# A change to a kernel

A Trainium2 kernel in Tile. Each change is traced through the code before it is run; then its result is given, and at the end why.

## The inputs

From the reference program:

~~~python
D_MODEL = 1024
BATCH = 1
SEQ = 256
DEPTH = 2
GRID_W = 64
CTX_LEN = 256
EPS = 1e-6
NEG_INF = -1e30
POOL_GROUPS = 4
POOL_GROUP_DIM = 128
POOL_DIM = POOL_GROUPS * POOL_GROUP_DIM
POOL_WINDOWS = (2, 4, 8, 16)
HEAD_DIM = 64
N_HEADS = 8
N_KV_HEADS = 2
GQA_GROUP = N_HEADS // N_KV_HEADS
Q_DIM = N_HEADS * HEAD_DIM
KV_DIM = N_KV_HEADS * HEAD_DIM
AB_IN_DIM = POOL_DIM + Q_DIM + 2 * KV_DIM
AB_OUT_DIM = POOL_DIM + Q_DIM
WINDOW = 128
BLOCK = 128
ROPE_THETA = 10000.0
GDN_HEADS = 8
GDN_HEAD_DIM = 128
GDN_DIM = GDN_HEADS * GDN_HEAD_DIM
CONV_K = 5
CHUNK = 64
GDN_IN_DIM = 4 * GDN_DIM + 4 * GDN_HEADS
D_FF = 2816
N_EXPERTS = 8
TOP_K = 2
D_EXPERT = 3584
kernel_name = 'hybrid_pool_swa_gdn_moe_dit'
_drawn_inputs = setup_inputs
def setup_inputs(seed: int = 0) -> dict:
    key = jax.random.key(seed)
    ks = jax.random.split(key, 40)
    f32 = jnp.float32
    D = D_MODEL
    def nrm(i, shape, scale):
        return jax.random.normal(ks[i], shape, f32) * scale
    def gain(i, n):
        return 1.0 + 0.05 * jax.random.normal(ks[i], (n,), f32)
    dt = jnp.exp(jax.random.uniform(ks[27], (2, GDN_HEADS), f32, minval=math.log(1e-3), maxval=math.log(1e-1)))
    dt_bias = dt + jnp.log(-jnp.expm1(-dt))
    return {
        'x': nrm(0, (BATCH, SEQ, D), 1.0),
        'c': nrm(1, (BATCH, D), 1.0),
        'ctx': nrm(2, (BATCH, CTX_LEN, D), 1.0),
        'c_ctx': nrm(3, (D,), 1.0),
        'l0_mod_w': nrm(4, (D, 6 * D), 0.5 * D ** -0.5),
        'l0_mod_b': nrm(5, (6 * D,), 0.02),
        'l0_mix_pre': gain(6, D),
        'l0_mix_post': gain(7, D),
        'l0_ffn_pre': gain(8, D),
        'l0_ffn_post': gain(9, D),
        'l0_w_in': nrm(10, (D, AB_IN_DIM), D ** -0.5),
        'l0_pool_w': nrm(11, (POOL_GROUPS, POOL_GROUP_DIM, POOL_GROUP_DIM), POOL_GROUP_DIM ** -0.5),
        'l0_pool_scale': gain(12, POOL_DIM),
        'l0_sinks': nrm(13, (N_HEADS,), 0.5),
        'l0_w_out': nrm(14, (AB_OUT_DIM, D), AB_OUT_DIM ** -0.5),
        'l0_ffn_w1': nrm(15, (D, D_FF), D ** -0.5),
        'l0_ffn_w3': nrm(16, (D, D_FF), D ** -0.5),
        'l0_ffn_w2': nrm(17, (D_FF, D), D_FF ** -0.5),
        'l1_mod_w': nrm(18, (D, 6 * D), 0.5 * D ** -0.5),
        'l1_mod_b': nrm(19, (6 * D,), 0.02),
        'l1_mix_pre': gain(20, D),
        'l1_mix_post': gain(21, D),
        'l1_ffn_pre': gain(22, D),
        'l1_ffn_post': gain(23, D),
        'l1_w_in': nrm(24, (D, GDN_IN_DIM), D ** -0.5),
        'l1_conv_w': nrm(25, (CONV_K, 3 * GDN_DIM), CONV_K ** -0.5),
        'l1_a_log': jnp.log(jax.random.uniform(ks[26], (2, GDN_HEADS), f32, minval=1.0, maxval=16.0)),
        'l1_dt_bias': dt_bias,
        'l1_out_norm': gain(28, GDN_HEAD_DIM),
        'l1_w_out': nrm(29, (GDN_DIM, D), GDN_DIM ** -0.5),
        'l1_router': nrm(30, (D, N_EXPERTS), D ** -0.5),
        'l1_moe_w1': nrm(31, (N_EXPERTS, D, D_EXPERT), D ** -0.5),
        'l1_moe_w3': nrm(32, (N_EXPERTS, D, D_EXPERT), D ** -0.5),
        'l1_moe_w2': nrm(33, (N_EXPERTS, D_EXPERT, D), D_EXPERT ** -0.5),
    }
def setup_inputs(seed=0):
    import zlib
    import numpy as np
    out = dict(_drawn_inputs(seed))
    spreads = {}
    factors = {'l0_sinks': 8.0, 'l1_mix_post': 2.87, 'l1_ffn_post': 4.36, 'l1_out_norm': 2.668}
    for name, (base, spread) in spreads.items():
        noise = np.random.default_rng([zlib.crc32(name.encode()), seed]).standard_normal(out[name].shape)
        drawn = base * np.exp(spread * noise) if base else spread * noise
        out[name] = jnp.asarray(drawn.astype(out[name].dtype))
    for name, factor in factors.items():
        out[name] = (out[name] * factor).astype(out[name].dtype)
    return out
~~~

## The kernel

This version passes the check below. Parts that the changes do not touch are left out, as marked.

~~~python
import math
from contextlib import ExitStack
import numpy as np
import concourse.bass as bass
import concourse.tile as tile
from concourse import mybir
from concourse._compat import with_exitstack
F32 = mybir.dt.float32
F32R = mybir.dt.float32r
I32 = mybir.dt.int32
AF = mybir.ActivationFunctionType
OP = mybir.AluOpType
AX = mybir.AxisListType
P = 128
D = 1024
KD = D // P
SEQ = 256
CTX = 256
T = SEQ + CTX
EPS = 1e-6
FFB = 22
NE = 8
FE = 3584
NCH = FE // 512
HD = 128
# ... lines 26 to 32 stand in the diff
    parts = {}
    parts["ident"] = np.eye(P)
    sel = np.zeros((P, 2, P))
    for r in range(2):
        sel[p % 32 == r, r, :] = 1.0
    parts["sel"] = sel.reshape(P, -1)
    parts["tri"] = (p[:, None] <= p[None, :]).astype(float)
    parts["trir"] = (p[:, None] >= p[None, :]).astype(float)
    parts["tris"] = (p[:, None] < p[None, :]).astype(float)
    parts["iota"] = np.broadcast_to(p[None, :], (P, P)).astype(float)
    parts["m16"] = ((p[:, None] % 32) // 16 == np.arange(32)[None, :] // 16).astype(float)
    parts["expand"] = np.repeat((p[:, None] // 16 == np.arange(8)[None, :]).astype(float), 16, 1)
    parts["m64"] = ((p[:, None] // 64 == p[None, :] // 64) & (p[:, None] // 16 != p[None, :] // 16)).astype(float)
    parts["id16"] = (p[:, None] % 16 == np.arange(16)[None, :]).astype(float)
    parts["ew"] = np.broadcast_to(np.arange(NE, 0, -1.0)[None, :], (P, NE))
    cols, at = [], 0
    for name, a in parts.items():
# ... lines 50 to 52 left out
        cols.append(a)
    return np.concatenate(cols, 1)
def _mixer_constants():
    half = 32
    inv = np.float32(10000.0) ** (-np.arange(0, half, 2, dtype=np.float32) / np.float32(half))
# ... lines 58 to 61 left out
    for p in range(P):
        d = p % 64
        f = d % 16
        ang = pos[d // 32] * inv[f]
# ... lines 66 to 72 left out
    for g, w in enumerate((2, 4, 8, 16)):
# ... lines 74 to 81 left out
def _layout(i):
# ... lines 83 to 85 left out
    o["ctx"] = a["ctx"][0]
    o["cT"] = np.stack([a["c"][0].reshape(KD, P).T, a["c_ctx"].reshape(KD, P).T], -1)
    for l in ("l0", "l1"):
        o[l + "_mod"] = a[l + "_mod_w"].reshape(2, 4, P, 12, 512).transpose(3, 0, 2, 1, 4).reshape(12, 2, P, 2048)
        o[l + "_modb"] = a[l + "_mod_b"].reshape(12, 512)
        o[l + "_pre"] = np.stack([a[l + "_mix_pre"].reshape(KD, P).T, a[l + "_ffn_pre"].reshape(KD, P).T], 1)
# ... lines 92 to 97 left out
    o["pool_s"] = a["l0_pool_scale"].reshape(4, P).T
# ... lines 99 to 105 left out
    blocks, taps = [], []
    for h0 in range(0, NH, 2):
        for c in (1, 2, 0, 3):
            for h in (h0, h0 + 1):
                at = c * NH * HD + h * HD
                blocks.append(w[:, at:at + HD].reshape(KD, P, HD).transpose(1, 0, 2))
                if c < 3:
                    taps.append(a["l1_conv_w"][:, at:at + HD].T)
    o["w_qkvz"] = np.stack(blocks, 0).reshape(4, 4, 2, P, 1024).transpose(0, 1, 3, 2, 4).reshape(4, 4, P, 2048)
# ... lines 115 to 118 left out
    o["out_norm"] = a["l1_out_norm"].reshape(HD, 1)
# ... lines 120 to 123 left out
    o["moe2"] = a["l1_moe_w2"].reshape(NE, NCH, 2, 2, P, D).transpose(0, 1, 2, 4, 3, 5).reshape(NE, NCH, 2, P, 2048)
    o["w_out1"] = a["l1_w_out"].reshape(4, 2, P, D).transpose(0, 2, 1, 3).reshape(4, P, 2048)
    return {k: np.ascontiguousarray(v) for k, v in o.items()}
class Ctx:
    pass
@with_exitstack
def trunk(ctx, tc, I, out, dbg=None, stop=None):
    nc = tc.nc
    dbg = dbg or {}
# ... lines 133 to 140 stand in the diff
    def psA():
        return pa.tile([P, 512], F32, tag="A", name="psA")
    def psB():
        return pb.tile([P, 512], F32, tag="B", name="psB")
    def f(ap):
        return ap.bitcast(F32)
    def dump(name, ap):
        if name in dbg:
            nc.sync.dma_start(dbg[name], ap)
# ... lines 150 to 161 left out
    for l in ("l0", "l1"):
# ... lines 163 to 166 left out
    for l in ("l0", "l1"):
        colm_ = cp.tile([P, 6, KD, 2], F32, name=f"colm_{l}")
        colm[l] = colm_
    def load(src, pool=None):
        t = (pool or rawp).tile([P, 2048], F32, tag="raw", name="raw")
        nc.sync.dma_start(t, src)
        return t
    def split_w(src, n=1024):
        hi = wp.tile([P, n], F32R, tag="whi", name="whi")
        lo = wp.tile([P, n], F32R, tag="wlo", name="wlo")
        S.activation(hi, src, AF.Copy)
        V.tensor_sub(lo, src, f(hi))
        return hi, lo
    def mm3(ps, ah, al, bh, bl, start, stop):
        TE.matmul(ps, ah, bh, start=start, stop=False)
        TE.matmul(ps, ah, bl, start=False, stop=False)
        TE.matmul(ps, al, bh, start=False, stop=stop)
# ... lines 184 to 186 left out
    S.activation(ce, cT, AF.Exp, scale=-1.0)
    V.tensor_scalar(ce, ce, 1.0, None, op0=OP.add)
# ... lines 189 to 192 left out
    def rstd_of(ss, n, scale):
        r = sp.tile([P, n], F32, tag=f"rstd{n}", name="rstd")
        S.activation(r, ss, AF.Ln, bias=eps, scale=scale)
        S.activation(r, r, AF.Exp, scale=-0.5)
        return r
    def prenorm_row(x_, w2):
        ss = sp.tile([P, 2], F32, tag="ss2", name="ss2")
        xn = []
        for i in range(2):
            xn_ = w2()
            S.activation(xn_, x_[:, i * 512:(i + 1) * 512], AF.Square, accum_out=ss[:, i:i + 1])
            xn.append(xn_)
        st = sp.tile([P, 1], F32, tag="ss", name="ss")
        V.tensor_add(st, ss[:, 0:1], ss[:, 1:2])
        r = rstd_of(st, 1, 1.0 / D)
        for i in range(2):
            V.tensor_scalar(xn[i], x_[:, i * 512:(i + 1) * 512], r, None, op0=OP.mult)
        return xn
    def to_hT(xns, streams, ab, hh, hl, w2, c0=0, keep=None):
        A, B = ab
        n = len(xns) * P
        for k in range(KD):
            ps = psA()
            for t, xn in enumerate(xns):
                TE.transpose(ps[:, t * P:(t + 1) * P], xn[k // 4][:, (k % 4) * P:(k % 4 + 1) * P], ident)
            hf = keep[:, k, :] if keep is not None else w2()[:, :n]
            for r, t0, nt in streams:
                cols = slice(t0 * P, (t0 + nt) * P)
                S.activation(hf[:, cols], ps[:, cols], AF.Identity, bias=B[:, k, r:r + 1], scale=A[:, k, r:r + 1])
            V.tensor_copy(hh[k][:, c0:c0 + n], hf)
            V.tensor_sub(hl[k][:, c0:c0 + n], hf, f(hh[k][:, c0:c0 + n]))
    def post_residual(x_, halves, grow, w2):
        ss = sp.tile([P, 2], F32, tag="ss2", name="ss2")
        tmps = []
        for i, ps in enumerate(halves):
            tmp = w2()
            S.activation(tmp, ps, AF.Square, accum_out=ss[:, i:i + 1])
            tmps.append(tmp)
        st = sp.tile([P, 1], F32, tag="ss", name="ss")
        V.tensor_add(st, ss[:, 0:1], ss[:, 1:2])
        r = rstd_of(st, 1, 1.0 / D)
        for i, ps in enumerate(halves):
            tmp = tmps[i]
            V.scalar_tensor_tensor(tmp, ps, r, grow[i], op0=OP.mult, op1=OP.mult)
# ... lines 237 to 239 left out
    for t in range(2):
        x_ = cp.tile([P, D], F32, name=f"x{t}")
        xt.append(x_)
    hp = ctx.enter_context(tc.tile_pool(name="hp", bufs=2))
    bts = []
    for i in range(2):
        bt_ = cp.tile([P, 512], F32, name=f"bt{i}")
        G.memset(bt_, 0.0)
        bts.append(bt_)
    glast = cp.tile([P, D], F32, name="glast")
    def hT_tiles(n=T):
        hi, lo = [], []
        for i in range(2):
            a_ = hp.tile([P, KD // 2, n], F32R, tag="hh", name="hh")
            b_ = hp.tile([P, KD // 2, n], F32R, tag="hl", name="hl")
# ... lines 255 to 260 left out
    l0 = ExitStack()
# ... lines 262 to 270 left out
    def w2():
        return wkp.tile([P, 512], F32, tag="w2", name="w2")
    def mod_chunk(l, j):
        vec, half = j // 2, j % 2
        raws = [load(I[l + "_mod"][j, s]) for s in range(2)]
        bt = bts[j % 2]
        nc.gpsimd.dma_start(bt[0:2, :], I[l + "_modb"][j:j + 1, :].to_broadcast([2, 512]))
        ps = psB()
        for k in range(KD):
            g = k % 4
            TE.matmul(ps[32 * g:32 * g + 32, :], cs[:, k, :], raws[k // 4][:, g * 512:(g + 1) * 512],
                      start=k < 4, stop=k >= 4, tile_position=(0, 32 * g))
        pt = w2()
        V.tensor_add(pt, ps, bt)
        if vec in (2, 5):
            post = w2()
            src = I[l + "_post"][vec // 3:vec // 3 + 1, half * 512:(half + 1) * 512]
            nc.gpsimd.dma_start(post, src.to_broadcast([P, 512]))
            for r in range(2 if l == "l0" else 1):
                key = (l, vec, r)
                dst = glast[:, half * 512:(half + 1) * 512] if key == ("l1", 5, 0) else w2()
                rows.setdefault(key, []).append(dst)
                ps2 = psB()
                TE.matmul(ps2, sel[:, r, :], pt, start=True, stop=True)
                V.tensor_mul(dst, ps2, post)
        else:
            ps2 = psB()
            for b in range(4):
                TE.transpose(ps2[:, b * P:(b + 1) * P], pt[:, b * P:(b + 1) * P], ident)
            v = ps2.rearrange("p (b j q) -> p b q j", b=4, j=4)[:, :, 0:2, :]
            V.tensor_reduce(colm[l][:, vec, half * 4:(half + 1) * 4, :], v, axis=AX.X, op=OP.add)
            if half == 1 and vec in (1, 4):
                A = cp.tile([P, KD, 2], F32, name=f"A_{l}{vec}")
                pre_b = pre[l][:, vec // 3, :, None].to_broadcast([P, KD, 2])
                V.scalar_tensor_tensor(A, colm[l][:, vec], 1.0, pre_b, op0=OP.add, op1=OP.mult)
                AB[l, vec // 3] = (A, colm[l][:, vec - 1])
    hh, hl = hT_tiles()
    with ExitStack() as mx:
# ... lines 309 to 327 left out
        qT = []
# ... lines 329 to 347 left out
                nx = mp.tile([P, 2, 272], F32, tag="us", name="us", bufs=2)
# ... lines 349 to 367 left out
        for s in range(5):
            raw = load(I["w_in"][s])
            for b in range(2):
                blk = 2 * s + b
                wh, wl = split_w(raw[:, b * 1024:(b + 1) * 1024])
# ... lines 373 to 380 left out
                elif blk == 8:
                    kT = rope(ps)
                else:
# ... lines 384 to 389 left out
                    for t2 in range(2):
                        vr = w2()
# ... lines 392 to 402 left out
        def attend(qt, kv):
# ... lines 404 to 435 left out
            for kt in range(nt):
# ... lines 437 to 442 left out
                else:
                    S.activation(pT, ps, AF.Copy)
                TE.matmul(pv, vrow[2 * (k0 // P + kt) + kv], pT, start=kt == 0, stop=kt == nt - 1)
            for hf_ in range(2):
                rr = slice(64 * hf_, 64 * hf_ + 64)
                src = pv[rr, :].rearrange("p (a b q) -> p a b q", a=2, b=2)[:, :, hf_, :]
                for a in range(2):
                    dh = ch[4 + 2 * kv + a][rr, qt * P:(qt + 1) * P]
                    S.activation(dh, src[:, a, :], AF.Copy)
                    V.tensor_sub(cl[4 + 2 * kv + a][rr, qt * P:(qt + 1) * P], src[:, a, :], f(dh))
        mods = [("l0", j) for j in (4, 5, 6, 7, 8, 9)]
        for qt in range(4):
            for kv in range(2):
# ... lines 456 to 458 left out
                if mods:
                    mod_chunk(*mods.pop(0))
        ys = {}
        for n in range(2):
            for t in range(4):
                ys[t, n] = psA() if n == 0 else psB()
            for s in range(2):
                raw = load(I["w_out"][n, s])
                for q in range(2):
                    wh, wl = split_w(raw[:, q * 1024:(q + 1) * 1024])
                    for kk in range(2):
                        k = 4 * s + 2 * q + kk
                        c = slice(kk * 512, (kk + 1) * 512)
                        for t in range(4):
                            tt = slice(t * P, (t + 1) * P)
                            mm3(ys[t, n], ch[k][:, tt], cl[k][:, tt], wh[:, c], wl[:, c], k == 0, k == KD - 1)
        for t in (2, 3, 0, 1):
            post_residual(xt[t], [ys[t, 0], ys[t, 1]], rows["l0", 2, 0 if t < 2 else 1], w2)
    for t in range(4):
        dump(f"xa{t}", xt[t])
    with ExitStack() as fx:
        fp = fx.enter_context(tc.tile_pool(name="fp", bufs=1))
# ... lines 481 to 484 left out
        to_hT([xns[t] for t in range(4)], [(0, 0, 2), (1, 2, 2)], AB["l0", 1], fh, fl, w2)
        gT = [[], []]
        mods = [("l0", 10), ("l0", 11)] + [("l1", j) for j in (0, 1, 2, 3, 6, 7, 8, 9)]
        for fb in range(FFB):
            raw = load(I["ffn13"][fb])
            ps = []
            for i in range(2):
                wh, wl = split_w(raw[:, i * 1024:(i + 1) * 1024])
                p_ = psA()
                for k in range(KD):
                    c = slice(k * P, (k + 1) * P)
                    mm3(p_, wh[:, c], wl[:, c], fh[k][:, :], fl[k][:, :], k == 0, k == KD - 1)
                ps.append(p_)
            sg = fp.tile([P, T], F32, tag="sg", name="sg", bufs=2)
            S.activation(sg, ps[0], AF.Silu)
            for half in range(2):
                if fb % 2 == 0:
                    gT[half].append(w2())
                hs = slice(half * SEQ, (half + 1) * SEQ)
                V.tensor_mul(gT[half][-1][:, (fb % 2) * SEQ:(fb % 2 + 1) * SEQ], sg[:, hs], ps[1][:, hs])
            if mods and fb % 2 == 1:
                mod_chunk(*mods.pop(0))
    def ffn_down(half):
        acc = {}
        for t in range(2):
            for n in range(2):
                acc[t, n] = psA()
        for s in range(FFB // 2):
# ... lines 513 to 515 left out
            S.activation(gh, gT[half][s], AF.Copy)
            V.tensor_sub(gl, gT[half][s], f(gh))
            for q in range(2):
                fb = 2 * s + q
                wh, wl = split_w(raw[:, q * 1024:(q + 1) * 1024])
                for t in range(2):
                    for n in range(2):
                        tt = slice(q * SEQ + t * P, q * SEQ + (t + 1) * P)
                        c = slice(n * 512, (n + 1) * 512)
                        mm3(acc[t, n], gh[:, tt], gl[:, tt], wh[:, c], wl[:, c], fb == 0, fb == FFB - 1)
            yield
        for t in range(2):
            post_residual(xt[2 * half + t], [acc[t, 0], acc[t, 1]], rows["l0", 5, half], w2)
    def stream_hT(half, ps_of):
        xns = [prenorm_row(xt[2 * half + t], w2) for t in range(2)]
        A, B = AB["l1", 0]
        hi = hp.tile([P, KD, SEQ], F32R, tag="hh", name="jh")
        lo = hp.tile([P, KD, SEQ], F32R, tag="hl", name="jl")
        for k2 in range(KD // 2):
            ps = ps_of()
            hf = w2()
            for j in range(2):
                k = 2 * k2 + j
                for t in range(2):
                    TE.transpose(ps[:, (2 * j + t) * P:(2 * j + t + 1) * P],
                                 xns[t][k // 4][:, (k % 4) * P:(k % 4 + 1) * P], ident)
                c = slice(j * SEQ, (j + 1) * SEQ)
                S.activation(hf[:, c], ps[:, c], AF.Identity, bias=B[:, k, half:half + 1], scale=A[:, k, half:half + 1])
            hs = hi[:, 2 * k2:2 * k2 + 2, :].rearrange("p k t -> p (k t)")
            S.activation(hs, hf, AF.Copy)
            V.tensor_sub(lo[:, 2 * k2:2 * k2 + 2, :].rearrange("p k t -> p (k t)"), hf, f(hs))
        return hi, lo
    for _ in ffn_down(1):
        pass
    hid = {1: stream_hT(1, psB)}
    l0.close()
# ... lines 552 to 562 stand in the diff
    nc.gpsimd.dma_start(alog.rearrange("p d t h -> p (d t h)"), I["a_log"].to_broadcast([P, 16]))
    dtb = lp.tile([P, 2, NH], F32, name="dtb")
    nc.gpsimd.dma_start(dtb.rearrange("p d h -> p (d h)"), I["dt_bias"].to_broadcast([P, 16]))
    onorm = lp.tile([P, 1], F32, name="onorm")
    nc.gpsimd.dma_start(onorm, I["out_norm"])
    V.tensor_scalar(onorm, onorm, 0.5, None, op0=OP.mult)
    mhalf = lp.tile([P, 16], F32, name="mhalf")
    V.memset(mhalf, -0.5)
    ones = lp.tile([P, P], F32, name="ones")
    V.memset(ones, 1.0)
    S.activation(alog, alog, AF.Exp)
    raw = rawp.tile([P, 2048], F32, tag="raw", name="raw")
    nc.sync.dma_start(raw[:, :256], I["w_ab"])
    abh = lp.tile([P, 256], F32R, name="abh")
    abl = lp.tile([P, 256], F32R, name="abl")
    S.activation(abh, raw[:, :256], AF.Copy)
# ... lines 579 to 583 left out
    def col(i):
        return slice(i * P, (i + 1) * P)
    def decays(half):
        jh, jl = hid[half]
        ps = psB()
        for k in range(KD):
            c = slice(k * 32, (k + 1) * 32)
            mm3(ps[0:32, 0:SEQ], abh[:, c], abl[:, c], jh[:, k, :], jl[:, k, :], k == 0, k == KD - 1)
        abT = w2()
        S.activation(abT[0:32, 0:SEQ], ps[0:32, 0:SEQ], AF.Copy)
        ps = psB()
        for t in range(2):
            TE.transpose(ps[:, t * 32:(t + 1) * 32], abT[0:32, col(t)], ident[0:32, 0:32])
        ab_ps = ps[:, 0:64].rearrange("p (t d c h) -> p d c t h", t=2, d=2, c=2)
        def small(name):
            return lp.tile([P, 2, 2, NH], F32, name=f"{name}{half}")
        ab2 = lp.tile([P, 2, 2, 2, NH], F32, tag="ab2", name="ab2")
        for d in range(2):
            V.tensor_add(ab2[:, d, 0], ab_ps[:, d, 0], dtb[:, d, None, :].to_broadcast([P, 2, NH]))
            V.tensor_copy(ab2[:, d, 1], ab_ps[:, d, 1])
        sgn = lp.tile([P, 2, 2, 2, NH], F32, tag="sgn", name="sgn")
        fl5 = lambda ap: ap.rearrange("p d c t h -> p (d c t h)")
        V.scalar_tensor_tensor(fl5(sgn), fl5(ab2), -1.0, fl5(ab2), op0=OP.mult, op1=OP.max)
        S.activation(sgn, sgn, AF.Exp, scale=-1.0)
        S.activation(sgn, sgn, AF.Ln, bias=1.0)
        gg = lp.tile([P, 2, 2, NH], F32, tag="gg", name="gg")
        lnb = lp.tile([P, 2, 2, NH], F32, tag="lnb", name="lnb")
        for d in range(2):
            V.scalar_tensor_tensor(gg[:, d], ab2[:, d, 0], 0.0, sgn[:, d, 0], op0=OP.max, op1=OP.add)
            V.scalar_tensor_tensor(lnb[:, d], ab2[:, d, 1], 0.0, sgn[:, d, 1], op0=OP.min, op1=OP.subtract)
            V.scalar_tensor_tensor(gg[:, d], gg[:, d], -1.0, alog[:, d].to_broadcast([P, 2, NH]),
                                   op0=OP.mult, op1=OP.mult)
        ps = psB()
# ... lines 617 to 620 left out
        g = Ctx()
        g.gam, g.nlb, g.cd, g.eg, g.neg_eg, g.bed = (small(n) for n in ("gam", "nlb", "cd", "eg", "neg_eg", "bed"))
        tot = lp.tile([P, 2, 2, NH], F32, tag="tot", name="tot")
# ... lines 624 to 627 left out
        V.tensor_scalar(g.neg_eg, g.eg, -1.0, None, op0=OP.mult)
        V.tensor_sub(g.nlb, g.gam, lnb)
        V.tensor_sub(g.bed, tot, g.nlb)
        S.activation(g.bed, g.bed, AF.Exp)
        return g
    def blocks(p_, c, half, ps_of):
        jh, jl = hid[half]
        raw = load(I["w_qkvz"][p_, c])
        ps = ps_of()
        for h in range(2):
            wh, wl = split_w(raw[:, h * 1024:(h + 1) * 1024])
# ... lines 639 to 648 stand in the diff
            S.activation(o[:, s], ps[:, s], AF.Copy, scale=convw[:, blk, 2:3])
            for j in (0, 1, 3, 4):
                sh = j - 2
# ... lines 652 to 667 stand in the diff
        G.tensor_tensor(ss, ss, mhalf[:, 0:4], op=OP.pow)
        V.tensor_tensor(dst.rearrange("p (t c) -> p t c", t=4), ps.rearrange("p (t c) -> p t c", t=4),
                        ss[:, :, None].to_broadcast([P, 4, HD]), op=OP.mult)
    def turned(src, ps_of):
        ps = ps_of()
        for i in range(4):
            TE.transpose(ps[:, col(i)], src[:, col(i)], ident)
# ... lines 675 to 699 stand in the diff
            TE.matmul(ps[:, col(i)], lhsT(i), rhs(i), start=True, stop=True)
        return ps
    def ht(h, t):
        return col(2 * h + t)
    dh = lambda ap: ap.rearrange("p (d s) -> p d s", d=2)
    def scores(u):
        g = decay[u.half]
        h0 = 2 * u.p
        u.P, u.QK = [], []
        for t in range(2):
            e = w2()
            ps = psB()
            for i in range(4):
                d, h = i // 2, i % 2
                TE.transpose(ps[:, col(i)], g.gam[:, d, t, h0 + h:h0 + h + 1].to_broadcast([P, P]), ident)
            for i in range(4):
# ... lines 716 to 726 stand in the diff
                    s = slice(256 * d, 256 * d + 256)
                    G.affine_select(dst[:, s].rearrange("p (h i) -> p h i", h=2),
                                    e[:, s].rearrange("p (h i) -> p h i", h=2), pattern=[[0, 2], [sg, P]],
                                    compare_op=op, fill=0.0, base=0, channel_multiplier=-sg)
# ... lines 731 to 741 stand in the diff
        N = 2 * n
        Pc = w2()[:, :N * 32].rearrange("p (n d h c) -> p n d h c", d=2, h=2, c=32)
        Pcf = Pc.rearrange("p n d h c -> p (n d h) c")
        for j, u in enumerate(us):
            for t in range(2):
                for q in range(4):
                    r = slice(32 * q, 32 * q + 32)
                    V.tensor_copy(Pcf[r, 8 * j + 4 * t:8 * j + 4 * t + 4, :],
                                  u.P[t][r, :].rearrange("p (s i) -> p s i", s=4)[:, :, 32 * q:32 * q + 32])
        V.tensor_mul(Pcf, Pcf, m16[:, None, :].to_broadcast([P, N, 32]))
        X = w2()
        Y = w2()
        half = lambda a, i: a[:, i * 256:i * 256 + N * 16].rearrange("p (n d s) -> p n d s", d=2, s=32)
        flat = lambda a, i: a[:, i * 256:i * 256 + N * 16].rearrange("p (n c) -> p n c", c=16)
        sh = lambda a, i: a[:, i * 256:i * 256 + N * 16].rearrange("p (n d h c) -> p n d h c", d=2, h=2, c=16)
        V.tensor_add(sh(X, 1)[:, :, 0, :, ::-1], Pc[:, :, 0, :, 0:16], Pc[:, :, 0, :, 16:32])
        V.tensor_add(sh(X, 0)[:, :, 1], Pc[:, :, 1, :, 0:16], Pc[:, :, 1, :, 16:32])
        V.stream_shuffle(half(X, 0)[:, :, 0], half(X, 1)[:, :, 0], rev16)
        V.tensor_copy(flat(Y, 0), id16[:, None, :].to_broadcast([P, N, 16]))
        Pd, Yc, Bc = flat(X, 0), flat(Y, 0), flat(Y, 1)
        for s in range(15):
            m = s + 1
# ... lines 764 to 775 stand in the diff
            G.tensor_tensor(Ye[:, d * 256:d * 256 + 256].rearrange("p (s b c) -> p s b c", s=2, b=8), src,
# ... lines 777 to 795 stand in the diff
        a, b = slice(0, 64), slice(64, 128)
        s4 = lambda ap: ap.rearrange("p (s i) -> p s i", s=4)
# ... lines 798 to 803 stand in the diff
            TE.matmul(ps[o, i * P:i * P + 64], Pt[r, i, o], s4(X2)[r, i, r], start=True, stop=True)
# ... lines 805 to 824 stand in the diff
            tt = (step, 1 - step)
            tile_ = lambda i: (i % 2, tt[i // 2])
            if st is None:
# ... lines 828 to 851 stand in the diff
                    src = ps5[:, 256 * d:256 * d + 256]
                    if step == 0:
                        S.activation(ot, src, AF.Copy)
                    else:
                        V.tensor_add(ot, ot, src)
                    for h in range(2):
                        V.scalar_tensor_tensor(ot[:, col(h)], ps4[:, col(2 * d + h)], g.eg[:, d, tt[d], h0 + h:h0 + h + 1],
                                               ot[:, col(h)], op0=OP.mult, op1=OP.add)
            if not last:
                ps3 = mm_heads(lambda i: u.kr[:, ht(*tile_(i))], lambda i: vs[:, col(i)])
                sn = w2()
                if st is None:
                    S.activation(sn, ps3, AF.Copy)
                else:
                    for i in range(4):
                        h, t = tile_(i)
# ... lines 868 to 924 stand in the diff
            acc[t, n] = psA()
    for s in range(4):
        raw = load(I["w_out1"][s])
        for q in range(2):
            k = 2 * s + q
            wh, wl = split_w(raw[:, q * 1024:(q + 1) * 1024])
# ... lines 931 to 937 stand in the diff
        dump(f"xc{t}", xt[t])
    l1.close()
    if stop == "l1":
        return
    wk.close()
    mo = ctx.enter_context(tc.tile_pool(name="mo", bufs=1))
    rw2 = ctx.enter_context(tc.tile_pool(name="rw2", bufs=2))
    tm = ctx.enter_context(tc.tile_pool(name="tm", bufs=4))
# ... lines 946 to 949 left out
    A1, B1 = AB["l1", 1]
# ... lines 951 to 953 left out
    for t in range(2):
        xn = prenorm_row(xt[t], m2)
        xns.append(xn)
        for i in range(2):
            s = slice(i * 512, (i + 1) * 512)
            S.activation(xnh[:, t, s], xn[i], AF.Copy)
            V.tensor_sub(xnl[:, t, s], xn[i], f(xnh[:, t, s]))
    lg_ps = psB()
    for k in range(KD):
        ps = psA()
        for t in range(2):
            TE.transpose(ps[:, col(t)], xns[t][k // 4][:, (k % 4) * P:(k % 4 + 1) * P], ident)
        hf = mo.tile([P, SEQ], F32, tag="hf", name="hf", bufs=2)
        S.activation(hf, ps[:, :SEQ], AF.Identity, bias=B1[:, k, 0:1], scale=A1[:, k, 0:1])
# ... lines 968 to 970 left out
    ps = psB()
# ... lines 972 to 975 left out
    ewb = C("ew")[:, None, :].to_broadcast([P, 2, NE])
    ohs, vals = [], []
    cur = lg
    for r in range(2):
        v_ = mo.tile([P, 2], F32, name=f"v{r}")
        V.tensor_reduce(v_, cur, axis=AX.X, op=OP.max)
        eq = mo.tile([P, 2, NE], F32, name=f"eq{r}")
        V.tensor_tensor(eq, cur, v_[:, :, None].to_broadcast([P, 2, NE]), op=OP.is_equal)
        V.tensor_mul(eq, eq, ewb)
        w_ = mo.tile([P, 2], F32, name=f"w{r}")
        V.tensor_reduce(w_, eq, axis=AX.X, op=OP.max)
        V.tensor_tensor(eq, eq, w_[:, :, None].to_broadcast([P, 2, NE]), op=OP.is_equal)
        ohs.append(eq)
        vals.append(v_)
        if r == 0:
            nx = mo.tile([P, 2, NE], F32, name="lg2")
            keep = mo.tile([P, 2, NE], F32, name="keep")
            V.tensor_scalar(keep, eq, -1.0, 1.0, op0=OP.mult, op1=OP.add)
            V.tensor_mul(nx, lg, keep)
            V.scalar_tensor_tensor(nx, eq, -3e38, nx, op0=OP.mult, op1=OP.add)
# ... lines 996 to 1000 left out
    V.tensor_scalar(g1, e2, 1.0, None, op0=OP.add)
# ... lines 1002 to 1006 left out
    V.tensor_mul(comb, ohs[0], g1[:, :, None].to_broadcast([P, 2, NE]))
    V.tensor_mul(ohs[1], ohs[1], e2[:, :, None].to_broadcast([P, 2, NE]))
# ... lines 1009 to 1011 left out
    ps = psB()
# ... lines 1013 to 1018 left out
    V.scalar_tensor_tensor(pos, picked, -4096.0, ps[:, 0:2 * NE].rearrange("p (t e) -> p t e", t=2),
                           op0=OP.mult, op1=OP.add)
    V.tensor_scalar(pos, pos, 4096.0, None, op0=OP.add)
    most = mo.tile([P, 1], F32, name="most")
    V.tensor_reduce(most, ps[:, 2 * NE:3 * NE], axis=AX.X, op=OP.max)
# ... lines 1024 to 1028 left out
    for t in range(2):
        y_ = mo.tile([P, D], F32, name=f"yacc{t}")
        G.memset(y_, 0.0)
        yacc.append(y_)
    iota = C("iota")
    def route(cols, base):
        n = len(cols)
        oh = mo.tile([P, 2, 2, P], F32R, tag="oh", name="oh", bufs=2)
        width = P if base else CAP
        if n < 2 or width < P:
            V.tensor_scalar(oh.rearrange("p t e s -> p (t e s)"), cst[:, 0:4 * P], 0.0, None, op0=OP.mult)
        for i, c in enumerate(cols):
            for t in range(2):
                V.tensor_scalar(oh[:, t, i, :width], iota[:, :width], float(base), c(pos, t), op0=OP.add, op1=OP.is_equal)
        xh = hp.tile([P, KD, 2, P], F32R, tag="hh", name="xh")
        xl = hp.tile([P, KD, 2, P], F32R, tag="hl", name="xl")
        for k in range(KD):
            ps = psB()
# ... lines 1047 to 1050 left out
            hf = mo.tile([P, SEQ], F32, tag="hf", name="hf", bufs=2)
# ... lines 1052 to 1055 left out
        ps = psB()
# ... lines 1057 to 1066 left out
    def expert(w, i, routed, gain):
        xh, xl, oT = routed
        y = [psB(), psB()]
        for c in range(NCH):
            h1, h3 = psA(), psA()
            for kh in range(2):
                raw1 = slab(w("moe1", c, kh))
                raw3 = slab(w("moe3", c, kh))
                for q in range(2):
                    for raw_, ps in ((raw1, h1), (raw3, h3)):
                        wh, wl = split_w(raw_[:, q * 1024:(q + 1) * 1024])
# ... lines 1078 to 1091 left out
            for fh_ in range(2):
                raw_ = slab(w("moe2", c, fh_))
                for q in range(2):
                    b = 2 * fh_ + q
                    wh, wl = split_w(raw_[:, q * 1024:(q + 1) * 1024])
# ... lines 1097 to 1100 left out
        yh_ = mo.tile([P, D], F32R, tag="yh", name="yh_", bufs=1)
        yl_ = mo.tile([P, D], F32R, tag="yl", name="yl_", bufs=1)
# ... lines 1103 to 1115 left out
    for p_ in range(NE // 2):
# ... lines 1117 to 1146 left out
~~~

## The check

Each version is built for the chip and then run in the instruction-level simulator with its race detector on. The run must end, and the outputs must be finite and agree with the reference within bounds. A version can fail by a data race, a semaphore race, a deadlock, NaN or inf, wrong values, a read of memory that it has not written, or a refusal by the build. The simulator fills memory that was never written with NaN and refuses most reads of bytes that still belong to an earlier tile. Tile gives a tile its slot at its first write; tiles of one tag take their slots in the order in which the code first writes them, while other ready work may be reordered; a deadlock over slots is found when the kernel is built.

## Change 1, to the kernel above

~~~diff
--- before.py
+++ after.py
@@ -26,7 +26,8 @@
 NH = 8
 BIG = 1e30
 CAP = 128
-NW = 28
+NW = 32
+NU = 11
 _CONST_COLS = {}
 def _constants():
     p = np.arange(P)
@@ -133,8 +134,8 @@
     V, S, G, TE = nc.vector, nc.scalar, nc.gpsimd, nc.tensor
     PSUM = bass.MemoryType.PSUM
     cp = ctx.enter_context(tc.tile_pool(name="cp", bufs=1))
-    rawp = ctx.enter_context(tc.tile_pool(name="rawp", bufs=4))
-    wp = ctx.enter_context(tc.tile_pool(name="wp", bufs=4))
+    rawp = ctx.enter_context(tc.tile_pool(name="rawp", bufs=3))
+    wp = ctx.enter_context(tc.tile_pool(name="wp", bufs=3))
     sp = ctx.enter_context(tc.tile_pool(name="sp", bufs=4))
     pa = ctx.enter_context(tc.tile_pool(name="pa", bufs=4, space=PSUM))
     pb = ctx.enter_context(tc.tile_pool(name="pb", bufs=4, space=PSUM))
@@ -552,11 +553,24 @@
     if stop == "l0":
         return
     down = ffn_down(0)
-    def fill(n):
-        for _ in range(n):
-            next(down, None)
+    def weave(main, steps, *others):
+        done = [0] * len(others)
+        for i, _ in enumerate(main):
+            for j, (g_, n) in enumerate(others):
+                while done[j] * steps < n * (i + 1):
+                    done[j] += 1
+                    next(g_, None)
+                    yield
+            yield
+    def run(*gens):
+        for g_ in gens:
+            for _ in g_:
+                pass
     l1 = ExitStack()
     lp = l1.enter_context(tc.tile_pool(name="lp", bufs=1))
+    up = l1.enter_context(tc.tile_pool(name="up", bufs=NU))
+    def u2():
+        return up.tile([P, 512], F32, tag="u2", name="u2")
     convw = lp.tile([P, 24, 5], F32, name="convw")
     nc.gpsimd.dma_start(convw, I["conv"])
     alog = lp.tile([P, 2, 1, NH], F32, name="alog")
@@ -639,10 +653,11 @@
             for k in range(KD):
                 s = slice(k * P, (k + 1) * P)
                 mm3(ps[:, h * SEQ:(h + 1) * SEQ], wh[:, s], wl[:, s], jh[:, k, :], jl[:, k, :], k == 0, k == KD - 1)
-        return ps
+            yield ps
     def conv_rows(p_, c, half, ps_of):
-        ps = blocks(p_, c, half, ps_of)
-        o = w2()
+        for ps in blocks(p_, c, half, ps_of):
+            yield
+        o = u2()
         for h in range(2):
             s = slice(h * SEQ, (h + 1) * SEQ)
             blk = 6 * p_ + 2 * c + h
@@ -652,16 +667,17 @@
                 a, b = h * SEQ + max(0, -sh), (h + 1) * SEQ - max(0, sh)
                 V.scalar_tensor_tensor(o[:, a:b], ps[:, a + sh:b + sh], convw[:, blk, j:j + 1], o[:, a:b],
                                        op0=OP.mult, op1=OP.add)
-        th = w2()
+            yield
+        th = u2()
         S.activation(th, o, AF.Tanh, scale=0.5)
         V.scalar_tensor_tensor(o, th, 1.0, o, op0=OP.add, op1=OP.mult)
         ps = ps_of()
         for i in range(4):
             TE.transpose(ps[:, col(i)], o[:, col(i)], ident)
-        return ps
+        yield ps
     def unit_rows(ps, dst, scale):
         ss = sp.tile([P, 4], F32, tag="ss4", name="ss4")
-        sq = w2()
+        sq = u2()
         S.activation(sq, ps, AF.Square)
         V.tensor_reduce(ss, sq.rearrange("p (t c) -> p t c", t=4), axis=AX.X, op=OP.add)
         V.tensor_scalar(ss, ss, 4.0 * EPS, scale, op0=OP.add, op1=OP.mult)
@@ -675,25 +691,38 @@
         dst = w2()
         S.activation(dst, ps, AF.Copy)
         return dst
-    def project(p_, half, ps_of):
-        u = Ctx()
-        u.p, u.half = p_, half
-        u.kr = w2()
-        unit_rows(conv_rows(p_, 0, half, ps_of), u.kr, 1.0)
-        u.kT = turned(u.kr, ps_of)
-        ps = conv_rows(p_, 1, half, ps_of)
-        u.vr = w2()
-        S.activation(u.vr, ps, AF.Copy, scale=0.5)
+    def project(us, half, ps_of):
+        for u in us:
+            for ps in conv_rows(u.p, 0, half, ps_of):
+                yield
+            u.kr = w2()
+            unit_rows(ps, u.kr, 1.0)
+            yield
+            u.kT = turned(u.kr, ps_of)
+            yield
+        for u in us:
+            for ps in conv_rows(u.p, 1, half, ps_of):
+                yield
+            u.vr = w2()
+            S.activation(u.vr, ps, AF.Copy, scale=0.5)
+            yield
+            if half == 0:
+                for ps in conv_rows(u.p, 2, half, ps_of):
+                    yield
+                q_ = u2()
+                unit_rows(ps, q_, float(HD))
+                yield
+                u.qT = turned(q_, ps_of)
+                yield
         if half == 0:
-            q_ = w2()
-            unit_rows(conv_rows(p_, 2, half, ps_of), q_, float(HD))
-            u.qT = turned(q_, ps_of)
-            ps = blocks(p_, 3, half, ps_of)
-            th = w2()
-            S.activation(th, ps, AF.Tanh, scale=0.5)
-            u.gate = w2()
-            V.scalar_tensor_tensor(u.gate, th, 1.0, ps, op0=OP.add, op1=OP.mult)
-        return u
+            for u in us:
+                for ps in blocks(u.p, 3, half, ps_of):
+                    yield
+                th = u2()
+                S.activation(th, ps, AF.Tanh, scale=0.5)
+                u.gate = w2()
+                V.scalar_tensor_tensor(u.gate, th, 1.0, ps, op0=OP.add, op1=OP.mult)
+                yield
     def mm_heads(lhsT, rhs):
         ps = psB()
         for i in range(4):
@@ -716,11 +745,6 @@
                 d, h = i // 2, i % 2
                 S.activation(e[:, col(i)], ps[:, col(i)], AF.Relu, bias=g.nlb[:, d, t, h0 + h:h0 + h + 1], scale=-1.0)
             S.activation(e, e, AF.Exp, scale=-1.0)
-            kk = psB()
-            for h in range(2):
-                TE.matmul(kk[:, col(h)], u.kT[:, ht(h, t)], u.kT[:, ht(h, t)], start=True, stop=True)
-                if u.half == 0:
-                    TE.matmul(kk[:, col(2 + h)], u.kT[:, ht(h, t)], u.qT[:, ht(h, t)], start=True, stop=True)
             def masked(dst, op):
                 for d in range(2):
                     sg = 1 - 2 * d
@@ -731,11 +755,22 @@
             if u.half == 0:
                 qk = w2()
                 masked(qk, OP.is_ge)
-                V.tensor_mul(dh(qk), dh(qk), kk[:, None, 256:512].to_broadcast([P, 2, 256]))
                 u.QK.append(qk)
             masked(e, OP.is_gt)
+            u.P.append(e)
+            yield
+            kk = psB()
+            for h in range(2):
+                TE.matmul(kk[:, col(h)], u.kT[:, ht(h, t)], u.kT[:, ht(h, t)], start=True, stop=True)
             V.tensor_mul(dh(e), dh(e), kk[:, None, 0:256].to_broadcast([P, 2, 256]))
-            u.P.append(e)
+            yield
+    def read_scores(u):
+        for t in range(2):
+            kk = psB()
+            for h in range(2):
+                TE.matmul(kk[:, col(h)], u.kT[:, ht(h, t)], u.qT[:, ht(h, t)], start=True, stop=True)
+            V.tensor_mul(dh(u.QK[t]), dh(u.QK[t]), kk[:, None, 0:256].to_broadcast([P, 2, 256]))
+            yield
     rev16 = [16 * (i // 16) + 15 - i % 16 for i in range(32)]
     def eliminate(us):
         n = 4 * len(us)
@@ -764,12 +799,14 @@
             V.stream_shuffle(Bc[:, :, 0:m], Yc[:, :, 0:m], [16 * (i // 16) + s for i in range(32)])
             V.tensor_mul(Bc[:, :, 0:m], Bc[:, :, 0:m], Pd[:, :, s:s + 1].to_broadcast([P, N, m]))
             V.tensor_sub(Yc[:, :, 0:m], Yc[:, :, 0:m], Bc[:, :, 0:m])
+            if s % 3 == 2:
+                yield
         V.stream_shuffle(half(Y, 1)[:, :, 0], half(Y, 0)[:, :, 0], rev16)
         for j, u in enumerate(us):
             u.Y = [(sh(Y, 1)[:, 2 * j + t, 0], sh(Y, 0)[:, 2 * j + t, 1]) for t in range(2)]
     def inverse(u, t):
         Pt = u.P[t].rearrange("p (s i) -> p s i", s=4)
-        Ye = w2()
+        Ye = u2()
         for d in range(2):
             src = u.Y[t][d]
             src = (src[:, :, ::-1] if d == 0 else src)[:, :, None, :].to_broadcast([P, 2, 8, 16])
@@ -777,19 +814,23 @@
                             expand[:, None, :, :].to_broadcast([P, 2, 8, 16]), op=OP.mult)
         Po = w2()
         G.tensor_tensor(Po.rearrange("p (s i) -> p s i", s=4), Pt, m64[:, None, :].to_broadcast([P, 4, P]), op=OP.mult)
+        yield
         ps = psB()
         for i in range(4):
             TE.transpose(ps[:, col(i)], Ye[:, col(i)], ident)
-        X = w2()
+        X = u2()
         S.activation(X, ps, AF.Copy)
+        yield
         ps = mm_heads(lambda i: Po[:, col(i)], lambda i: X[:, col(i)])
         Gs = X
         S.activation(Gs, ps, AF.Copy)
         H = Ye
         for it in range(3):
+            yield
             ps = mm_heads(lambda i: Gs[:, col(i)], lambda i: H[:, col(i)])
-            H = Po if it % 2 == 0 else w2()
+            H = Po if it % 2 == 0 else u2()
             V.tensor_sub(H, Ye, ps)
+        yield
         ps = psB()
         for i in range(4):
             TE.transpose(ps[:, col(i)], H[:, col(i)], ident)
@@ -798,6 +839,7 @@
         X2 = Gs
         S.activation(s4(X2)[a, 0:2, 0:64], s4(ps)[a, 0:2, 0:64], AF.Copy)
         S.activation(s4(X2)[b, 2:4, 64:128], s4(ps)[b, 2:4, 64:128], AF.Copy)
+        yield
         ps = psB()
         for i in range(4):
             r, o = (a, b) if i < 2 else (b, a)
@@ -805,20 +847,22 @@
         G2 = Ye
         S.activation(s4(G2)[b, 0:2, 0:64], s4(ps)[b, 0:2, 0:64], AF.Copy, scale=-1.0)
         S.activation(s4(G2)[a, 2:4, 0:64], s4(ps)[a, 2:4, 0:64], AF.Copy, scale=-1.0)
+        yield
         ps = psB()
         for i in range(4):
             r, o = (a, b) if i < 2 else (b, a)
             TE.matmul(ps[r, i * P:i * P + 64], G2[o, i * P:i * P + 64], s4(H)[o, i, o], start=True, stop=True)
         V.tensor_copy(s4(H)[a, 0:2, b], s4(ps)[a, 0:2, 0:64])
         V.tensor_copy(s4(H)[b, 2:4, a], s4(ps)[b, 2:4, 0:64])
-        return H
+        u.T[t] = H
+        yield
     state = {}
     def scan(u):
         g = decay[u.half]
         h0 = 2 * u.p
         lat = u.half == 0
         st = state.get(u.p)
-        Ti = [inverse(u, t) for t in range(2)]
+        Ti = u.T
         if lat:
             u.o = [w2() for _ in range(2)]
         for step in range(2):
@@ -828,24 +872,27 @@
                 rv = lambda i: u.vr[:, ht(*tile_(i))]
             else:
                 ps = mm_heads(lambda i: u.kT[:, ht(*tile_(i))], lambda i: st[:, col(i)])
-                r = w2()
+                r = u2()
                 for i in range(4):
                     h, t = tile_(i)
                     V.scalar_tensor_tensor(r[:, col(i)], ps[:, col(i)], g.neg_eg[:, i // 2, t, h0 + h:h0 + h + 1],
                                            u.vr[:, ht(h, t)], op0=OP.mult, op1=OP.add)
                 rv = lambda i: r[:, col(i)]
+                yield
             ps = mm_heads(lambda i: Ti[tile_(i)[1]][:, col(i)], rv)
             last = lat and step == 1
             if not last:
-                vs = w2()
+                vs = u2()
                 for d in range(2):
                     s = slice(256 * d, 256 * d + 256)
                     V.tensor_tensor(vs[:, s].rearrange("p (h c) -> p h c", h=2), ps[:, s].rearrange("p (h c) -> p h c", h=2),
                                     g.bed[:, d, tt[d], h0:h0 + 2, None].to_broadcast([P, 2, HD]), op=OP.mult)
+            yield
             if lat:
-                y = w2()
+                y = u2()
                 S.activation(y, ps, AF.Copy)
                 ps4 = mm_heads(lambda i: u.qT[:, ht(*tile_(i))], lambda i: st[:, col(i)])
+                yield
                 ps5 = mm_heads(lambda i: u.QK[tt[i // 2]][:, col(i)], lambda i: y[:, col(i)])
                 for d in range(2):
                     ot = u.o[tt[d]][:, 0:256]
@@ -868,57 +915,84 @@
                         V.scalar_tensor_tensor(sn[:, col(i)], st[:, col(i)], g.cd[:, i // 2, t, h0 + h:h0 + h + 1],
                                                ps3[:, col(i)], op0=OP.mult, op1=OP.add)
                 st = sn
+            yield
         state[u.p] = st
-    yh = lp.tile([P, KD, SEQ], F32R, name="yh")
-    yl = lp.tile([P, KD, SEQ], F32R, name="yl")
+    yhl = []
     def gated(u):
         ss = sp.tile([P, 4], F32, tag="ss4", name="ss4")
-        sq = w2()
+        sq = u2()
         for t in range(2):
             S.activation(sq[:, t * 256:t * 256 + 256], u.o[t][:, 0:256], AF.Square)
         V.tensor_reduce(ss, sq.rearrange("p (t c) -> p t c", t=4), axis=AX.X, op=OP.add)
         V.tensor_scalar(ss, ss, 1.0 / HD, EPS, op0=OP.mult, op1=OP.add)
         G.tensor_tensor(ss, ss, mhalf[:, 0:4], op=OP.pow)
-        on = w2()
+        if not yhl:
+            yhl.append(hp.tile([P, KD, SEQ], F32R, tag="hh", name="yh"))
+            yhl.append(hp.tile([P, KD, SEQ], F32R, tag="hl", name="yl"))
+        yh, yl = yhl
+        yield
+        on = u2()
         ps = psB()
         for t in range(2):
             for h in range(2):
                 i = 2 * t + h
                 S.activation(on[:, col(i)], u.o[t][:, col(h)], AF.Copy, scale=ss[:, i:i + 1])
                 TE.transpose(ps[:, ht(h, t)], on[:, col(i)], ident)
-        y = w2()
+        y = u2()
         V.scalar_tensor_tensor(y, ps, onorm, u.gate, op0=OP.mult, op1=OP.mult)
         hs = yh[:, 2 * u.p:2 * u.p + 2, :].rearrange("p k t -> p (k t)")
         S.activation(hs, y, AF.Copy)
         V.tensor_sub(yl[:, 2 * u.p:2 * u.p + 2, :].rearrange("p k t -> p (k t)"), y, f(hs))
+        yield
+    def chain(us):
+        for u in us:
+            yield from scores(u)
+        yield from eliminate(us)
+        a, b = us
+        def inv(u):
+            u.T = {}
+            for _ in zip(inverse(u, 0), inverse(u, 1)):
+                yield
+        def rest(u):
+            if u.half == 0:
+                yield from read_scores(u)
+            yield from scan(u)
+            if u.half == 0:
+                yield from gated(u)
+        yield from inv(a)
+        yield from weave(inv(b), 10, (rest(a), 10))
+        yield from rest(b)
+    def quad(i, half):
+        us = []
+        for p_ in (2 * i, 2 * i + 1):
+            u = Ctx()
+            u.p, u.half = p_, half
+            us.append(u)
+        return us
+    def prepare():
+        yield from down
+        hid[0] = stream_hT(0, psA)
+        yield
+        decay[0] = decays(0)
+        yield
+    def gates():
+        for m in (4, 5, 10, 11):
+            mod_chunk("l1", m)
+            yield
     decay = {1: decays(1)}
-    us = []
-    for p_ in range(4):
-        us.append(project(p_, 1, psB))
-        fill(1)
-        scores(us[-1])
-        if p_ % 2:
-            eliminate(us[-2:])
-            fill(1)
-            for u in us[-2:]:
-                scan(u)
-                fill(1)
-    fill(99)
-    hid[0] = stream_hT(0, psA)
+    q0, q1 = quad(0, 1), quad(1, 1)
+    run(weave(project(q0, 1, psB), 20, (down, 2)))
+    run(weave(chain(q0), 40, (project(q1, 1, psB), 26), (down, 4)))
+    prep = prepare()
+    run(weave(chain(q1), 30, (prep, 8)), prep)
     for t in range(4):
         dump(f"xb{t}", xt[t])
-    decay[0] = decays(0)
-    us = []
-    mods = [("l1", j) for j in (4, 5, 10, 11)]
-    for p_ in range(4):
-        us.append(project(p_, 0, psA))
-        scores(us[-1])
-        if p_ % 2:
-            eliminate(us[-2:])
-            for u in us[-2:]:
-                scan(u)
-                gated(u)
-                mod_chunk(*mods.pop(0))
+    l0, l1_ = quad(0, 0), quad(1, 0)
+    run(project(l0, 0, psA))
+    second = project(l1_, 0, psA)
+    run(weave(chain(l0), 50, (second, 60)), second)
+    gt = gates()
+    run(weave(chain(l1_), 50, (gt, 4)), gt)
     acc = {}
     for t in range(2):
         for n in range(2):
@@ -931,7 +1005,7 @@
             for t in range(2):
                 for n in range(2):
                     c = slice(n * 512, (n + 1) * 512)
-                    mm3(acc[t, n], yh[:, k, col(t)], yl[:, k, col(t)], wh[:, c], wl[:, c], k == 0, k == KD - 1)
+                    mm3(acc[t, n], yhl[0][:, k, col(t)], yhl[1][:, k, col(t)], wh[:, c], wl[:, c], k == 0, k == KD - 1)
     for t in range(2):
         post_residual(xt[t], [acc[t, 0], acc[t, 1]], rows["l1", 2, 0], w2)
     for t in range(2):
~~~

### Trace

1. The diff in order.
- `NW` 28 to 32, new `NU = 11`. `rawp` and `wp` go from 4 to 3 bufs.
- `fill` is replaced by `weave` and `run`. A new pool `up` has tag `u2`.
- `blocks`, `conv_rows` and `project` become generators; their temporaries move to `u2`.
- `scores` splits off `read_scores`, whose `kk` is another psB tile.
- `eliminate`, `inverse` and `scan` become generators, and `inverse` stores `u.T[t]`.
- `yh`/`yl` move from `lp` to `hp` tags `hh`/`hl`, made lazily in `gated`.
- `chain`, `quad`, `prepare` and `gates` schedule everything. The output matmul reads `yhl`.

2. Space. One `w2` or `u2` tile is 2 KiB per partition. In the l1 phase `w2` grows 8 KiB and `u2` adds 22. `rawp` gives back 8, `wp` 8 (two tags of 4 KiB) and `yh`/`yl` 16. The net is -2 KiB, and the l0 phase shrinks by 8. Growth is negative, so no further sum is needed.

3. Do 3 raw slots suffice? `mod_chunk` holds 2. `blocks` holds one across its first yield while `down` holds one, which makes 2. The gates run only beside `chain(l1_)`, which loads nothing. The loads of `slab` are left out. `split_w` tiles are never held across a yield, so one `whi` and one `wlo` are live in the printed users.

4. `hp` slots. Each of `hh`/`hl` has 2 slots of 8 KiB. `hid[1]` holds one and `hid[0]` the other. `yh` is first written inside `chain(l0)`, after every half-1 projection and `decays(1)` have read `hid[1]`, so its slot can be had. The bytes under `yh` are therefore old `jh` bytes wherever `yh` is not written.

5. PSUM. `down` holds the 4 psA slots until its `post_residual`. `prepare` uses `yield from down` before `stream_hT(0, psA)`, so that order holds. On psB, project holds 1 across yields, the scan holds 1, and the inverse evacuates before each yield. One new allocation makes 3 of 4. Half 0 projects on psA, with 1 held.

6. Trip counts of `inverse`. Yields come after `Po` (1), after `X` (2), three in the `it` loop (5), after the loop (6), after `X2` (7), after `G2` (8), and after `u.T[t] = H` (9). Does `zip(inverse(u, 0), inverse(u, 1))` leave `u.T[1]` unset? No: on the ninth pair both generators have executed `u.T[t] = H`. `inv` yields 9 times.

7. `weave(inv(b), 10, (rest(a), 10))`. The inner test is `while done[j] * steps < n * (i + 1)`, that is `done*10 < 10*(i+1)`. At i=0 done becomes 1, at i=4 it is 5, and at i=8, the last trip of `inv(b)`, it is 9. Then the `for` over `main` ends, and nothing drains the others. So `rest(a)` gets exactly 9 `next` calls. Is that enough?

8. Half 1: `scan` starts with `st is None`. Step 0 yields after `vs` and at its end (2); step 1 yields after `r`, after `vs` and at the end (3). That is 5 yields, and the sixth `next` runs `state[u.p] = st`. Nine calls suffice, so states for p=0..3 exist. `chain` has 8+5+9+18+5 = 45 yields here. `project(q1)` needs 27 calls, and 45*26/40 exceeds that, so q1 is complete before `chain(q1)`.

9. Half 0: `read_scores` yields 2. `scan` has a state, so each step yields after `r`, after `vs`, after `ps4` and at the end: 4 per step, 8 in all. `gated` yields 2. The sum is 12, and completion needs 13 calls, or 12 to pass the `yl` write. With 9 calls `rest(a)` stops at 2+4+3 = 9: step 1 of the scan, suspended right after `ps4`. Step 1's `ps5`, `state[u.p] = st` and all of `gated(a)` are never issued.

10. Could a later line resume it? The generator object is created inside the call, `(rest(a), 10)`, and no name keeps it. After the weave comes `yield from rest(b)` only. The outer `run(weave(chain(l0), 50, (second, 60)), second)` drains `second`, not `rest(a)`. So it is dropped.

11. Which blocks go missing? `quad(0, 0)` gives p=0 and 1, with a being p=0; `quad(1, 0)` gives 2 and 3, with a being p=2. `gated` writes `yh[:, 2 * u.p:2 * u.p + 2, :]`. Only p=1 (k 2,3) and p=3 (k 6,7) are written. For p=0 (k 0,1) and p=2 (k 4,5) neither `yh` nor `yl` has a writer. `yhl` itself is filled by `gated(b)`, so there is no Python error.

12. The reader: `mm3(acc[t, n], yhl[0][:, k, col(t)], yhl[1][:, k, col(t)], ...)` runs over k = 0..7. Its first matmul, k=0, reads `yhl[0][:, 0, 0:128]`, bytes this tile never wrote and which last held `jh`. That is a read of another tile's data on any schedule.

13. Does the build deadlock before that? Take `w2` at its tightest, with `chain(l0)` entering `inv(b)`: 4 states, 9 projected tiles (the dropped unit's gate has no reader), 4 `QK`, 2 `P` of b, `Y`, 2 `T` of a and 2 `Po`. `second` has had 27 calls, which is 6 tiles. The total is 30 of 32. When `u.o` is first written, `second` has had 39 calls (7 tiles): 4+9+2+2+2+2+7+2 = 30. In phase 2, at `inv(b)`, roughly 28 are live with `gT[0]` and the l0 rows. No program-order point passes 32.

14. `u2`: two inverses hold `Ye`, `X` and the it=1 `H`, 6 in all; scan holds 2; project holds 2. That makes 10 of 11, and `r` has its last read before `vs` is written. It fits.

15. Engine legality. `read_scores` multiplies an SBUF tile by one PSUM operand on VectorE. GpSimd touches only SBUF in `inverse`. `yh` keeps dtype and shape. No new operand breaks a PSUM rule of the Trainium skill's PSUM page: GpSimd has no PSUM operand and VectorE takes one.

16. Weighing. Slots and space close by count. The certain fault is the undrained `rest(a)` in half 0: `gated` is skipped for p=0 and p=2, and the output projection then reads unwritten parts of `yh`/`yl`. Wrong values or NaN would only come after that read. The forecast is a refused or flagged read of memory the tile never wrote, first met at k=0 of the `w_out1` matmuls.

Verdict before the run: it reads memory that it has not written, or goes out of bounds (chance of passing: 4 in 100).

### Result

The version read memory that it had not written, or went out of bounds.

~~~text
RuntimeError: Attempt to read data for sbuf tensor yh_8271 (id: 1087) accessed memory that's potentially conflicting with
  - jh_4078 (line 533, id: 610)
~~~

## Trying a fix

Steps 9 to 12 found this: nothing drains `rest(a)` in half 0. In the message, `yh_8271` is the `yhl[0]` read by `mm3`, and `jh_4078`, line 533, is `stream_hT`'s earlier `hh` tile. The repair finishes the same generator before `rest(b)`, including both `yh`/`yl` writes.

~~~diff
--- before.py
+++ after.py
@@ -961,5 +961,7 @@
                 yield from gated(u)
         yield from inv(a)
-        yield from weave(inv(b), 10, (rest(a), 10))
+        ra = rest(a)
+        yield from weave(inv(b), 10, (ra, 10))
+        yield from ra
         yield from rest(b)
     def quad(i, half):
~~~

Draining `ra` issues the last `ps5` and `gated` for p=0 and p=2, so all eight k blocks are written. `gate` now stays live: `w2` reaches 31 of 32 when `u.o` is written, and `sn` comes after the last read of `kr`, so 31 again. The drained steps run after both inverses, so `u2` and psB demand falls. `chain(l0)` grows to 55 yields, harmless to `second`. A hidden numerical fault remains possible, but a pass is likely. Chance of passing: 88 in 100.

The patched version deadlocked.

~~~text
DeadlockException: Deadlock detected!
Tile w2_7973 (needed by I-7974, InstTensorScalarPtr from kernel.py::915) is waiting for a slot of tag 'w2' (without tag= or offset=, a tile's tag is its name) of pool 'wkp' (bufs=32); all of that tag's slots are held by w2_5411, w2_5664, w2_6297, w2_6394, w2_6490, w2_6570, w2_6583, w2_6663, w2_6756, w2_6836, w2_6929, w2_6992, w2_7055, w2_7068, w2_7153, w2_7175, w2_7186, w2_7191, w2_7208, w2_7241, w2_7252, w2_7359, w2_7372, w2_7455, w2_7460, w2_7507, w2_7680, w2_7685, w2_7690, w2_7804, w2_7805, w2_7816.
Tile raw_8492 (needed by I-8493, InstDMACopy from kernel.py::173) is waiting for a slot of tag 'raw' (without tag= or offset=, a tile's tag is its name) of pool 'rawp' (bufs=3); all of that tag's slots are held by raw_8335, raw_8337, raw_8490.
[cut]
~~~

### A second try, on top of the first

The drain is gone as a fault; its patch fell short, because `gate` of `a` now has a reader. `w2_7973`, line 915, is `sn` of `rest(a)`. The first forecast ended `u.P` at `Po`, yet `inverse` reads `Pt` again after `X2`. At `sn`, the 32 holders are 4 states, 9 projected tiles, 4 `QK`, 2 `P` of `b`, 2 `T`, 2 `Po`, 2 `u.o` and 7 from `second`: `sn` is the 33rd. The wait for `raw_8492` likely follows from it; the message is cut. `(second, 60)` has made 39 calls then, past its 33rd, which writes a seventh tile. At 50 it has made 32 calls and holds six, so the peak is 32. `NW = 33` adds one spare slot out of the 2 KiB that step 2 left over.

~~~diff
--- before.py
+++ after.py
@@ -27,5 +27,5 @@
 BIG = 1e30
 CAP = 128
-NW = 32
+NW = 33
 NU = 11
 _CONST_COLS = {}
@@ -993,5 +993,5 @@
     run(project(l0, 0, psA))
     second = project(l1_, 0, psA)
-    run(weave(chain(l0), 50, (second, 60)), second)
+    run(weave(chain(l0), 50, (second, 50)), second)
     gt = gates()
     run(weave(chain(l1_), 50, (gt, 4)), gt)
~~~

With `P` counted through its last read, `w2` peaks at 32 of 33 in `chain(l0)`: once at `u.o` and again at `sn`, since `kr` is released between. `second` needs 47 calls and `chain(l0)` yields 55 times, so it still completes inside. `u2` stays at 10 of 11 under any alignment: 6 inverse, 2 scan, 2 project. The l1 space equals the passing kernel's. What remains is a numerical fault hidden so far. Chance of passing: 88 in 100.

The patched version passed the check.

The run confirms that the undrained `ra` and the `w2` overflow are cured together; the patched version was not run on a chip. The first try's "31 of 32" is false: in program order it is 33 when `u.o` is written, and 33 again at `sn`, where the build stopped. The first try never named `u.P`, so the second try's sentence that it "ended `u.P` at `Po`" is not what it wrote. By count `NW = 33` or the ratio 50 alone would fit; neither ran alone. The ratio gives up some of `second`'s lead. `project(q1, 1, psB)` is undrained too, safe by count.

## Why change 1 failed

The deciding rule is the check's: it refuses most reads of bytes that still belong to an earlier tile, and this matmul's read is one of them. The earlier kernel called `scan(u)` and `gated(u)` directly, and both ran to completion.

The second rule is Tile's: a tile gets its slot at its first write, and a held slot returns only after its tile's last access. Finishing `gated` gave the gate of `a` a reader.

A chip would be harmed: by the code, four of the eight k blocks would feed leftover bytes into the projection. Not run.

The trace in hindsight. Steps 6, 7, 9, 10 and 11 decided it, and their counts hold: 9 yields, 9 calls, 12 yields needed, 13 calls to finish. Step 12 names the read that the message reports.

Step 13 is false in "4+9+2+2+2+2+7+2 = 30". When `u.o` is first written, the two `u.P` tiles of b are still live, because `Pt[r, i, o]` is read before `G2`. Four states, nine projected, four `QK`, two `P`, two `T`, two `Po`, seven of `second` and two `u.o` make 32. It still fits 32, with `sn` following the last read of `kr`, but it leaves no slot for the gate of `a`. The first try added one tile to a total that was two short, and the build then deadlocked.

Its "roughly 28" for phase 2 is an estimate, partly on left-out lines. The result settles that the build found no slot deadlock in the version with change 1 alone.

To carry over. When straight calls become generators interleaved by a weaver that ends with its main generator, count the yields of each side generator against the calls it gets, in every mode (here half 0 and half 1), and find the line that drains the remainder. Then recount the slots with the drained code in place, holding each tile to its last read.
